# A change to a kernel

A Trainium2 kernel in raw Bass. Each change is traced through the code before it is run; then its result is given, and at the end why.

## The inputs

From the reference program:

~~~python
D_MODEL = 1024
BATCH = 1
SEQ = 2048
DEPTH = 1
DEC_BATCH = 1
DEC_SEQ = 64
PAST_LEN = 512
CHUNK = 64
QBLOCK = 128
HEAD_DIM = 64
N_HEADS = (D_MODEL // 2) // HEAD_DIM
N_KV_HEADS = 2
IDX_HEADS = 8
IDX_DIM = 32
TOPK_MAX = 256
MEM_TOKENS = 256
MEM_HEADS = 4
MEM_WIDTH = MEM_HEADS * HEAD_DIM
POOL_WIDTH = D_MODEL // 4
POOL_GROUPS = 4
POOL_WINDOWS = (2, 4, 8, 16)
POOL_HIST = 15
ATTN_WIDTH = N_HEADS * HEAD_DIM
MIX_WIDTH = POOL_WIDTH + ATTN_WIDTH + MEM_WIDTH
D_FF = 2816
CONV_W = 3
ROPE_THETA = 500000.0
ROT_DIM = HEAD_DIM // 4
IDX_ROT_DIM = IDX_DIM // 4
EPS = 1e-6
SPLITS = (POOL_WIDTH, N_HEADS * HEAD_DIM, N_KV_HEADS * HEAD_DIM, N_KV_HEADS * HEAD_DIM,
          IDX_HEADS * IDX_DIM, IDX_DIM, IDX_HEADS, MEM_WIDTH)
IN_WIDTH = sum(SPLITS)
kernel_name = "hybrid_pool_dsa_memory_streaming_step"
~~~

The reference program's inputs, by name, type and shape:

~~~text
x_prompt: float32 [1, 2048, 1024]
x_sample: float32 [1, 64, 1024]
mem_prompt: float32 [1, 256, 1024]
cache_k: float32 [1, 1, 512, 2, 64]
cache_v: float32 [1, 1, 512, 2, 64]
cache_kidx: float32 [1, 1, 512, 32]
cache_mem_k: float32 [1, 1, 256, 4, 64]
cache_mem_v: float32 [1, 1, 256, 4, 64]
state_pool: float32 [1, 1, 15, 256]
state_ffn_conv: float32 [1, 1, 2, 5632]
norm1: float32 [1, 1024]
w_in: float32 [1, 1024, 1576]
q_norm: float32 [1, 64]
k_norm: float32 [1, 64]
pool_w: float32 [1, 4, 64, 64]
pool_scale: float32 [1, 256]
mem_norm: float32 [1, 1024]
w_mem_k: float32 [1, 1024, 256]
w_mem_v: float32 [1, 1024, 256]
mem_q_norm: float32 [1, 64]
mem_k_norm: float32 [1, 64]
w_out: float32 [1, 1024, 1024]
norm2: float32 [1, 1024]
w_up: float32 [1, 1024, 5632]
conv_w: float32 [1, 3, 5632]
conv_b: float32 [1, 5632]
w_down: float32 [1, 2816, 1024]
~~~

## The kernel

This version passes the check below. Parts that the changes do not touch are left out, as marked.

~~~python
import math
import numpy as np
from contextlib import ExitStack
import concourse.bass as bass
import concourse.mybir as mybir
from concourse.alu_op_type import AluOpType as ALU
F32, F32R, I32 = mybir.dt.float32, mybir.dt.float32r, mybir.dt.int32
ACT = mybir.ActivationFunctionType
AX = mybir.AxisListType
P = 128
D, SEQ, TS, PAST = 1024, 2048, 64, 512
ROWS = SEQ + TS
KC = D // P
NB = SEQ // P
HD, NH, NKV = 64, 8, 2
GQ = NH // NKV
IH, ID = 8, 32
MT, MH = 256, 4
PW, PG, HIST = 256, 4, 15
WINDOWS = (2, 4, 8, 16)
FF = 2816
FT = FF // P
CHUNK = 64
EPS = 1e-6
U0, Q0, K0, V0, QI0, KI0, WI0, QM0, INW = 0, 256, 768, 896, 1024, 1280, 1312, 1320, 1576
RAW = 3
GROUPS = ((0, 512), (512, 1024), (1024, 1320), (1320, 1576))
LS = PAST + TS
TOPK_P, TOPK_S = min(256, SEQ // 4), min(256, LS // 4)
SLOT_Q, SLOT_QI, SLOT_QM, SLOT_K, SLOT_KI = 0, 8, 16, 20, 22
NSLOT = 23
# ... lines 32 to 35 left out
RING = 3
# ... lines 37 to 40 left out
    def __init__(self, eng, sem, done=0):
        self.eng, self.sem, self.done = eng, sem, done
    def step(self, instruction):
        instruction.then_inc(self.sem, 1)
        self.done = self.done + 1
        self.eng.wait_ge(self.sem, self.done)
RSQRT_SEED = 1597463007.0
def rsqrt(dve, st, r, v, t, signal=None):
    st.step(dve.tensor_scalar(r.bitcast(I32), v.bitcast(I32), -0.5, RSQRT_SEED, ALU.mult, ALU.add))
    for i in range(4):
        st.step(dve.tensor_tensor(t, r, r, ALU.mult))
        st.step(dve.scalar_tensor_tensor(t, t, -0.5, v, ALU.mult, ALU.mult))
        last = dve.scalar_tensor_tensor(r, t, 1.5, r, ALU.add, ALU.mult)
# ... lines 54 to 61 left out
class Pool_:
    def __init__(self, nc, ctx, tag):
        self.nc, self.ctx, self.tag = nc, ctx, tag
    def sb(self, name, shape, dt=F32):
        return self.ctx.enter_context(self.nc.sbuf_tensor(f"{self.tag}_{name}", shape, dt))
    def ps(self, name, shape, dt=F32):
        return self.ctx.enter_context(self.nc.psum_tensor(f"{self.tag}_{name}", shape, dt))
    def sem(self, name):
        return self.ctx.enter_context(self.nc.semaphore(f"{self.tag}_{name}"))
# ... lines 71 to 73 left out
        def _(pool):
            used = sorted(nc.released_uncleared_semaphores)
            assert used == list(range(used[0], used[-1] + 1))
            pool.sem_clear(range(used[0], used[-1] + 1))
def phase_memory(nc, t, keep):
    with ExitStack() as ctx:
        m = Pool_(nc, ctx, "mem")
        mem = m.sb("mem", [P, 2, D])
        wraw = m.sb("wraw", [P, KC, 512])
        whi, wlo = m.sb("whi", [P, KC, 512], F32R), m.sb("wlo", [P, KC, 512], F32R)
        gain = m.sb("gain", [P, KC])
# ... lines 85 to 88 left out
        junk = m.sb("junk", [P, D])
        ss, rs, tmp = m.sb("ss", [P, 2]), m.sb("rs", [P, 2]), m.sb("tmp", [P, 8])
        ssh, rsh = m.sb("ssh", [P, 8]), m.sb("rsh", [P, 8])
        xhi, xlo = m.sb("xhi", [P, KC, P], F32R), m.sb("xlo", [P, KC, P], F32R)
# ... lines 93 to 98 stand in the diff
        dve_steps, pool_steps, stored = m.sem("dve"), m.sem("pool"), m.sem("stored")
        ident = keep["ident"]
        LOADS = 11
        block = ctx.enter_context(nc.Block())
        @block.sync
        def _(sp):
# ... lines 105 to 117 left out
            for dst, src in loads:
                sp.dma_start(dst, src, allow_slow_non_contiguous=len(dst.shape) == 2).then_inc(loaded, 16)
# ... lines 120 to 126 stand in the diff
                    dst = t[name].rearrange("l b (m p) h d -> (l b m) p (h d)", p=P)[i]
                    sp.dma_start(dst, kv[:, i, 256 * n:256 * n + 256]).then_inc(stored, 16)
            sp.wait_ge(stored, 64)
        @block.gpsimd
        def _(pool):
            pool.memset(ident[:, :], 0.0).then_inc(pool_steps, 1)
            pool.wait_ge(pool_steps, 1)
            pool.affine_select(out=ident[:, :], in_=ident[:, :], compare_op=ALU.not_equal, fill=1.0, base=0,
                               pattern=[[-1, P]], channel_multiplier=1).then_inc(ident_ready, 1)
        @block.scalar
        def _(act):
            act.wait_ge(loaded, 16 * LOADS)
            for i in range(2):
                act.activation(junk[:, :], mem[:, i, :], ACT.Square, accum_out=ss[:, i:i + 1]).then_inc(squares, 1)
                act.wait_ge(squares, i + 1)
            for c in range(KC):
                act.activation(whi[:, c, :], wraw[:, c, :], ACT.Identity, scale=gain[:, c:c + 1]).then_inc(w_hi, 1)
            for i in range(2):
                act.wait_ge(xt, i + 1)
                if i:
                    act.wait_ge(product, i)
                for h in range(2):
                    ins = act.activation(xhi[:, 4 * h:4 * h + 4, :], ps_x[:, 512 * h:512 * h + 512].rearrange("p (c n) -> p c n", n=P), ACT.Copy)
                ins.then_inc(x_hi, 1)
        @block.tensor
        def _(pe):
            pe.wait_ge(ident_ready, 1)
            pe.wait_ge(loaded, 16 * LOADS)
            for i in range(2):
                if i:
                    pe.wait_ge(x_lo, i)
                for c in range(KC):
                    ins = pe.transpose(ps_x[:, P * c:P * c + P], mem[:, i, P * c:P * c + P], ident[:, :])
                ins.then_inc(xt, 1)
                pe.wait_ge(x_lo, i + 1)
                pe.wait_ge(w_lo, KC)
                for c in range(KC):
                    for n, (a, b) in enumerate(((xhi, whi), (xhi, wlo), (xlo, whi))):
                        ins = pe.matmul(ps_kv[:, i, :], a[:, c, :], b[:, c, :], start=(c == 0 and n == 0), stop=(c == KC - 1 and n == 2))
                ins.then_inc(product, 1)
            for g in range(7):
                pe.wait_ge(stacked, (1, 2, 3, 4, 5, 5, 6)[g])
                if g >= 2:
                    pe.wait_ge(kept, g - 1)
# ... lines 171 to 176 stand in the diff
            dve.wait_ge(squares, 2)
            st.step(dve.tensor_scalar(ss[:, :], ss[:, :], 1.0 / D, EPS, ALU.mult, ALU.add))
            rsqrt(dve, st, rs[:, :], ss[:, :], tmp[:, 0:2])
            for c in range(KC):
                dve.wait_ge(w_hi, c + 1)
                dve.scalar_tensor_tensor(wlo[:, c, :], wraw[:, c, :], gain[:, c:c + 1], whi[:, c, :].bitcast(F32),
                                         ALU.mult, ALU.subtract).then_inc(w_lo, 1)
# ... lines 184 to 206 left out
            for g in range(7):
                dve.wait_ge(turned, g + 1)
                src = ps_t[:, g % 2, :].rearrange("p (s n) -> p s n", n=P)
                if g < 4:
                    ins = dve.tensor_copy(keep["mkT"][:, g // 2, :, P * (g % 2):P * (g % 2) + P], src)
# ... lines 212 to 214 left out
                        ins = dve.tensor_copy(dst, ps_t[:, g % 2, :].rearrange("p (c h n) -> p h c n", h=NKV, n=P)[:, j])
# ... lines 216 to 221 stand in the diff
    last = dve.tensor_tensor(out[:, :, n:2 * n], x, out[:, :, 0:n].bitcast(F32), ALU.subtract)
    if signal is not None:
        last.then_inc(signal, 1)
def split_index(dve, st, out, x, key, signal=None):
    hi, lo = ((0, 2), (1, 3)) if key else ((0, 1), (2, 3))
    part = lambda n: out[:, :, ID * n:ID * n + ID]
    for n in hi:
        first = dve.tensor_copy(part(n), x)
    st.step(first)
    for n in lo:
# ... lines 232 to 237 stand in the diff
    with ExitStack() as ctx:
        m = Pool_(nc, ctx, "proj")
        wraw, w_loaded = keep["w_in"], keep["w_in_loaded"]
# ... lines 241 to 259 stand in the diff
        consts, gain_loaded = m.sem("consts"), m.sem("gain_loaded")
        w_hi, w_lo = m.sem("w_hi"), m.sem("w_lo")
# ... lines 262 to 265 left out
        heads_ready, turned, read_act = m.sem("heads_ready"), m.sem("turned"), m.sem("read_act")
        stored = [m.sem("stored0"), m.sem("stored1")]
        cleared, turned_stored, dve_steps, old_ready, pool_out = m.sem("cleared"), m.sem("turned_stored"), m.sem("dve"), m.sem("old_ready"), m.sem("pool_out")
        ident = keep["ident"]
# ... lines 270 to 315 left out
        block = ctx.enter_context(nc.Block())
        @block.sync
        def _(sp):
            def load_rows(n, u, T):
                sp.dma_start(x[0:T, u, :], xrows("x_prompt", "x_sample", "b (n p) d -> (b n) p d", n, T)).then_inc(x_loaded[u], 16)
            def load_rope(n, u, T):
                if T == P:
                    src = t["rope_table"][0:SEQ].rearrange("(n p) w -> n p w", p=P)[bass.ds(n, 1)].rearrange("n p w -> p (n w)")
                else:
                    src = t["rope_table"][PAST:LS]
# ... lines 326 to 334 stand in the diff
                (band0[:, :, :], t["band_first"].rearrange("g p n -> p g n")),
                (band_old[96:P, :, :], t["band_old"].rearrange("g p n -> p g n")),
                (u_old_s[P - HIST:P, :], t["state_pool"].rearrange("l b r w -> (l b r) w")),
# ... lines 338 to 340 left out
            ):
                sp.dma_start(dst, src, allow_slow_non_contiguous=len(dst.shape) == 2).then_inc(consts, 16)
# ... lines 343 to 362 left out
            def store_turned(n, u, T, i):
                sp.wait_ge(read_act, N_T * (n + 1))
                sp.dma_start(t["sT"][bass.ds(n, 1)].rearrange("n p (s w) -> p (n s) w", w=P)[:, :, 0:T], sT[:, :, 0:T].bitcast(F32)).then_inc(turned_stored, 16)
                at = bass.ds(n * P, P) if T == P else slice(SEQ, ROWS)
# ... lines 367 to 369 left out
                if isinstance(n, int) and n >= NB - 1:
                    name = "new_pool_prompt" if T == P else "new_pool_sample"
                    sp.dma_start(t[name].rearrange("l b r w -> (l b r) w"), pr[T - HIST:T, u, U0:Q0]).then_inc(pool_out, 16)
# ... lines 373 to 375 left out
            sp.wait_ge(stored[0], 16 * STORES * (NB // 2 + 1))
            sp.wait_ge(stored[1], 16 * STORES * (NB // 2))
            sp.wait_ge(turned_stored, 32 * (NB + 1))
            sp.wait_ge(pool_out, 32)
        @block.gpsimd
        def _(pool):
            pool.memset(pool_w[:, :, :], 0.0).then_inc(cleared, 1)
            pool.memset(u_old_s[:, :], 0.0).then_inc(cleared, 1)
        @block.scalar
        def _(act):
# ... lines 386 to 393 stand in the diff
                    ins = act.activation(xhi[:, 4 * h:4 * h + 4, 0:T], ps_x[:, 512 * h:512 * h + 512].rearrange("p (c n) -> p c n", n=P)[:, :, 0:T], ACT.Copy)
                ins.then_inc(x_hi, 1)
            def square(n, u, T, i):
                act.wait_ge(x_loaded[u], 16 * (i + 1))
                act.wait_ge(squares, n)
                act.activation(junk[0:T, :], x[0:T, u, :], ACT.Square, accum_out=ss[0:T, u:u + 1]).then_inc(squares, 1)
            def first_square(n, u, T, i):
                if isinstance(n, int) and n == 0:
# ... lines 402 to 407 stand in the diff
                    act.wait_ge(old_ready, n)
                for g, (a, b) in enumerate(GROUPS):
                    if g == 1 and not (isinstance(n, int) and n == NB):
                        square(n + 1, 1 - u, TS if isinstance(n, int) and n + 1 == NB else P, i + u)
                    if g == 3 and not (isinstance(n, int) and n == 0):
                        place_heads(n - 1, P)
                    act.wait_ge(product, 4 * n + g + 1)
                    act.activation(pr[0:T, u, a:b], ps_g[0:T, g, 0:b - a], ACT.Identity, scale=rs[0:T, u:u + 1]).then_inc(product_read, 1)
            def place_heads(n, T):
                act.wait_ge(turned_stored, 32 * n)
                for g in range(6):
                    k = min(4, NSLOT - 4 * g)
                    act.wait_ge(turned, N_T * n + g + 1)
                    src = ps_t[:, g % 2, :].rearrange("p (s n) -> p s n", n=P)[:, 0:k, 0:T]
                    act.activation(sT[:, 4 * g:4 * g + k, 0:T], src, ACT.Copy).then_inc(read_act, 1)
# ... lines 423 to 435 left out
        def _(pe):
# ... lines 437 to 465 left out
            def mix_pool(n, u, T, i):
# ... lines 467 to 471 left out
                first = isinstance(n, int) and n == 0
# ... lines 473 to 477 left out
                ins.then_inc(turned, 1)
# ... lines 479 to 481 left out
                ins.then_inc(turned, 1)
            pipeline(main=product_of, turn=turn, finish=mix_pool, loop=pe.Fori)
        @block.vector
        def _(dve):
            st = Steps(dve, dve_steps)
            st.step(dve.memset(u_old[:, :], 0.0))
            dve.memset(tmp[:, :], 0.0).then_inc(old_ready, 1)
# ... lines 489 to 495 stand in the diff
                st.step(dve.tensor_scalar(hgain[:, 10, :], hgain[:, 10, :], HD ** -0.5, None, ALU.mult))
# ... lines 497 to 508 left out
            def rotate(x1, x2, both, cos, sin, w):
# ... lines 510 to 514 left out
                last = dve.tensor_tensor(both, a, b, ALU.add)
# ... lines 516 to 553 left out
class Rows:
    def __init__(self, n):
# ... lines 556 to 560 left out
        self.keep = TOPK_S if self.sample else (TOPK_P if self.S > TOPK_P else 0)
        self.groups = [self.tiles[a:a + 4] for a in range(0, len(self.tiles), 4)]
        self.units = [self.segs[a:a + 2] for a in range(0, len(self.segs), 2)]
        self.at = SEQ if self.sample else P * n
BLOCKS = [Rows(n) for n in range(NB + 1)]
def phase_attend(nc, t, keep):
    with ExitStack() as ctx:
# ... lines 568 to 578 stand in the diff
        firsts, idle = m.sb("firsts", [P, 2, 9]), m.sb("idle", [P, 1])
        top, beyond = firsts[:, 0, 0:8], firsts[:, 1, :]
# ... lines 581 to 583 left out
        wanted = m.sb("wanted", [P, 8])
        ps_i, ps_l = m.ps("ps_i", [P, 512]), m.ps("ps_l", [P, 4, 512])
# ... lines 586 to 598 stand in the diff
        qi_loaded, index_keys_loaded = [m.sem("qi_loaded0"), m.sem("qi_loaded1")], m.sem("index_keys_loaded")
        tables_loaded, first_keys = m.sem("tables_loaded"), m.sem("first_keys")
        raw_scores, relu_ready, paired = m.sem("raw_scores"), m.sem("relu_ready"), m.sem("paired")
        seg_kept, scores_taken, pool_steps = m.sem("seg_kept"), m.sem("scores_taken"), m.sem("pool")
        logits, masked, exp_done = m.sem("logits"), m.sem("masked"), m.sem("exp_done")
        turned, copied, pv_done, rows_ready = m.sem("turned"), [m.sem("copied0"), m.sem("copied1")], m.sem("pv_done"), m.sem("rows_ready")
        stored, dve_steps, tie_steps, general_steps = m.sem("stored"), m.sem("dve"), m.sem("ties"), m.sem("general")
        ident = keep["ident"]
# ... lines 607 to 610 left out
        segs_before, units_before, groups_before = [0], [0], [0]
# ... lines 612 to 650 left out
        def copy_groups(act, b, h, between=None, exponentials=None):
            count = len(b.groups) if h < NH else 2
            for g in range(count):
# ... lines 654 to 676 left out
                for w, dst, src in pieces:
                    src = src.rearrange("p (s n) -> p s n", n=P)[:, :, 0:b.T]
# ... lines 679 to 684 left out
        block = ctx.enter_context(nc.Block())
        @block.sync
        def _(sp):
            sT = t["sT"].rearrange("n p (s w) -> s p n w", w=P)
# ... lines 689 to 698 left out
            def load_index(n):
# ... lines 700 to 704 left out
                src = t["sT"][n].rearrange("p (s w) -> p s w", w=P)
                sp.dma_start(qi[:, u, :, 0:b.T].bitcast(F32), src[:, SLOT_QI:SLOT_QI + IH, 0:b.T]).then_inc(qi_loaded[u], 16)
            def load(b):
# ... lines 708 to 710 left out
                src = t["sT"][b.n].rearrange("p (s w) -> p s w", w=P)
# ... lines 712 to 718 left out
            sp.dma_start(kiT[:, :].rearrange("p (n w) -> p n w", w=P).bitcast(F32), sT[SLOT_KI, :, 0:NB]).then_inc(index_keys_loaded, 16)
# ... lines 720 to 726 left out
            for b in BLOCKS:
# ... lines 728 to 730 left out
                    sp.wait_ge(copied[e], count)
# ... lines 732 to 738 stand in the diff
            def weigh(b, s, half):
                w = b.segs[s][1] - b.segs[s][0]
                group = 2 * (index_segs(b) + s) + half
                at = relu[0:b.T, group % RING, :, 0:w]
                pool.wait_ge(relu_ready, 4 * group + 4)
                weights = keep["w8"][0:b.T, b.n, 4 * half:4 * half + 4].unsqueeze(2).broadcast_to([b.T, 4, w])
                st.step(pool.tensor_tensor(at, at, weights, ALU.mult))
                return at
            for b in BLOCKS[2:]:
                for s, (lo, hi) in enumerate(b.segs):
                    first_four, last_four = weigh(b, s, 0), weigh(b, s, 1)
                    pool.tensor_tensor(last_four, first_four, last_four, ALU.add).then_inc(paired, 1)
                    pool.wait_ge(paired, index_segs(b) + s + 1)
                    st.step(pool.tensor_tensor(last_four[:, 0:2], last_four[:, 0:2], last_four[:, 2:4], ALU.add))
                    if s == 0 and b.n >= 4:
                        pool.wait_ge(scores_taken, b.n - 3)
                    pool.tensor_tensor(scores[0:b.T, b.n % 2, lo:hi], last_four[:, 0], last_four[:, 1], ALU.add).then_inc(seg_kept, 1)
            pool.wait_ge(seg_kept, segs_before[-1] - segs_before[2])
# ... lines 757 to 914 left out
        def _(dve):
            st = Steps(dve, dve_steps)
            def pick(b, part):
                T, S = b.T, b.S
# ... lines 919 to 977 left out
            def leave_out_rest(b, own):
                T, S = b.T, b.S
# ... lines 980 to 1046 left out
            def divide(b, q):
# ... lines 1048 to 1052 left out
                src = ps_o[0:T, :].rearrange("p (h d) -> p h d", d=P)
                dst = rows[0:T, 256 * q:256 * q + 256].rearrange("p (h d) -> p h d", d=HD)
                scale = inv[0:T, u, 4 * q:4 * q + 4].unsqueeze(2).broadcast_to([T, 4, HD])
# ... lines 1056 to 1080 left out
HALF = ROWS // 2
NS, SUB = 3, HALF // 3
PROMPT_1 = SEQ - HALF
EDGES = [(a, min(a + P, HALF)) for a in range(0, HALF, P)]
def first(i):
    return isinstance(i, int) and i == 0
# ... lines 1087 to 1096 left out
        steps.done = start + (count - (peel - 1)) * per
def row_tiles(ch, starts):
    tiles = []
    cuts = sorted(set(starts) | ({PROMPT_1} if ch else set()) | {HALF})
    for lo, hi in zip(cuts[:-1], cuts[1:]):
        for a in range(lo, hi, P):
            w = min(P, hi - a)
# ... lines 1104 to 1110 stand in the diff
        tiles = row_tiles(ch, [SUB * s for s in range(NS)])
        early = ch
        xs = m.sb("xs", [P, 2, len(tiles), P])
        sq, acc = m.sb("sq", [P, 2, HALF]), m.sb("acc", [P, HALF])
# ... lines 1115 to 1121 stand in the diff
        pool_steps, dve_steps = m.sem("pool"), m.sem("dve")
        block = ctx.enter_context(nc.Block())
        @block.sync
        def _(sp):
            def load(i):
# ... lines 1127 to 1136 stand in the diff
                    for r, (_, w, kind, row) in enumerate(tiles):
                        sp.dma_start(xs[0:w, u, r, :], t[f"x_{kind}"][0, row:row + w, bass.ds((2 * i + u) * P, P)]).then_inc(x_loaded[u], 16)
            iterations(sp, load, KC // 2, peel=2)
            for half in range(2):
                sp.wait_ge(w_lo[half], KC // 2 - early)
                sp.dma_start(raw_up[:, half, :, :], up_columns(t, half, 0)).then_inc(up_loaded[half], 16)
        @block.gpsimd
        def _(pool):
            st = Steps(pool, pool_steps)
            def split(hi, lo, raw, ready):
                st.step(pool.tensor_tensor(hi, raw, ones[:, 0:1].unsqueeze(1).broadcast_to([P, KC, P]), ALU.mult))
                pool.tensor_tensor(lo, raw, hi.bitcast(F32), ALU.subtract).then_inc(ready, 1)
            def body(i):
# ... lines 1150 to 1156 stand in the diff
            iterations(pool, body, KC // 2, steps=st, peel=2)
            for q in range(4):
                e, half = q // 2, q % 2
                pool.wait_ge(up_loaded[half], 16)
                if q >= 2:
                    pool.wait_ge(product[q - 2], KC // 2)
                split(up_hi[:, q], up_lo[:, q], raw_up[:, half, :, P * e:P * e + P], up_ready)
            pool.wait_ge(up_ready, 4)
        @block.tensor
        def _(pe):
            def columns(i):
                for u in range(2):
                    if not (first(i) and early):
                        pe.wait_ge(w_lo[u], i + 1 - early)
                    if not first(i):
                        pe.wait_ge(kept[u], i)
                    for k in range(KC):
                        pe.wait_ge(mix_lo, k + 1)
                        for n, (a, b) in enumerate(((whi, nhi), (whi, nlo), (wlo, nhi))):
                            for s in range(NS):
                                pe.matmul(ps_h[:, u, s, 0:SUB], a[:, u, k, :], b[:, k, SUB * s:SUB * s + SUB], start=(k == 0 and n == 0), stop=False)
                    pe.wait_ge(x_loaded[u], 16 * len(tiles) * (i + 1))
                    for r, (col, w, _, _) in enumerate(tiles):
                        s, o = col // SUB, col % SUB
                        ins = pe.matmul(ps_h[:, u, s, o:o + w], xs[0:w, u, r, :], ident[0:w, 0:w], start=False, stop=(o + w == SUB))
                    ins.then_inc(product[u], 1)
            iterations(pe, columns, KC // 2, peel=2)
            for u in range(2):
                pe.wait_ge(added[u], KC // 2)
            for j, (lo, hi) in enumerate(EDGES):
                ins = pe.matmul(ps_n[0:hi - lo, j:j + 1], acc[:, lo:hi], ones[:, 0:1], start=True, stop=True)
            ins.then_inc(summed, 1)
        @block.scalar
# ... lines 1190 to 1196 stand in the diff
                    act.wait_ge(product[u], i + 1)
                    if not first(i):
                        act.wait_ge(added[u], i)
                    src = ps_h[:, u, :, 0:SUB]
                    act.activation(sq[:, u, :].rearrange("p (s n) -> p s n", s=NS), src, ACT.Square)
                    act.activation(hT[:, bass.ds(2 * i + u, 1), :].rearrange("p c (s n) -> p (c s) n", s=NS), src, ACT.Copy).then_inc(kept[u], 1)
            iterations(act, keep, KC // 2)
        @block.vector
        def _(dve):
# ... lines 1206 to 1208 left out
            for k in range(KC):
                dve.wait_ge(mix_hi, k + 1)
# ... lines 1211 to 1226 left out
            for j in range(len(EDGES)):
                ins = dve.tensor_scalar(diag[:, j, :], ident[:, :], rs[:, j:j + 1], None, ALU.mult)
            ins.then_inc(scaled, 1)
            dve.wait_ge(scaled, 1)
def up_columns(t, half, it):
# ... lines 1232 to 1239 stand in the diff
        m = Pool_(nc, ctx, f"ffn{ch}")
        raw_down, gain = m.sb("raw_down", [P, 2, D]), m.sb("gain", [P, KC])
        down_hi, down_lo = m.sb("down_hi", [P, 2, D], F32R), m.sb("down_lo", [P, 2, D], F32R)
        a_hi, a_lo = m.sb("a_hi", [P, 2, HALF], F32R), m.sb("a_lo", [P, 2, HALF], F32R)
        up = m.sb("up", [P, HALF + 4])
        gv = m.sb("gv", [P, 2, HALF])
        idle = m.sb("idle", [P, 2])
        taps = m.sb("taps", [P, 8, 2])
# ... lines 1248 to 1250 left out
        tap_ready, convolved, gated, a_full, a_high, a_ready = (m.sem(n) for n in ("tap_ready", "convolved", "gated", "a_full", "a_high", "a_ready"))
# ... lines 1252 to 1254 left out
        mixed = [m.sem(f"mixed{k}") for k in range(KC)]
        wide = ps_u[:, 1, :, :].rearrange("p s n -> p (s n)")
        y_turned, y_kept, stored = m.sem("y_turned"), m.sem("y_kept"), [m.sem("stored0"), m.sem("stored1")]
        NIT = FT // 2
        runs = [(0, HALF, 2)] if ch == 0 else [(0, PROMPT_1, 2), (PROMPT_1, HALF, 4)]
        out_tiles = row_tiles(ch, [0])
        block = ctx.enter_context(nc.Block())
        @block.sync
        def _(sp):
            sp.dma_start(gain[:, :], t["norm2"].rearrange("l (c p) -> p (l c)", p=P), allow_slow_non_contiguous=True).then_inc(gain_loaded, 16)
            def load(it):
                if not first(it):
                    for half in range(2):
                        if not (isinstance(it, int) and it == 1):
                            sp.wait_ge(up_ready, 4 * it - 5 + half)
                        sp.dma_start(raw_up[:, half, :, :], up_columns(t, half, it)).then_inc(raw_loaded[half], 16)
                if not first(it):
                    sp.wait_ge(down_ready, it)
                sp.dma_start(raw_down[:, :, :], t["w_down"].rearrange("l (f p) d -> p (l f) d", p=P)[:, bass.ds(it * 2, 2), :]).then_inc(down_loaded, 16)
            iterations(sp, load, NIT, peel=2)
            if ch == 0:
                for u in range(2):
                    sp.wait_ge(up_ready, 4 * (NIT - 1) - 1 + u)
                    sp.dma_start(raw_up[:, u, :, 0:P], out_columns(t, u)).then_inc(raw_loaded[u], 16)
                sp.wait_ge(unit_done, 4 * NIT)
                load_mixed(sp, t, 1, nlo, mixed)
            for i, (_, w, kind, row) in enumerate(out_tiles):
                sp.wait_ge(y_kept, i + 1)
                sp.dma_start(t[f"y_{kind}"][0, row:row + w, :], gv[0:w, i % 2, 0:D]).then_inc(stored[i % 2], 16)
            sp.wait_ge(stored[0], 16 * ((len(out_tiles) + 1) // 2))
            sp.wait_ge(stored[1], 16 * (len(out_tiles) // 2))
            if ch == 0:
                for k in range(KC):
                    sp.wait_ge(mixed[k], 16)
        @block.gpsimd
        def _(pool):
# ... lines 1291 to 1310 left out
            for c in range(1, KC, 2):
                pool.wait_ge(n_hi, c + 1)
                pool.tensor_tensor(nlo[:, c, :], gv[:, c % 2, :], nhi[:, c, :].bitcast(F32), ALU.subtract).then_inc(n_lo[1], 1)
            iterations(pool, body, NIT, steps=st, peel=2)
            split_down(NIT - 1)
            if ch == 0:
# ... lines 1317 to 1322 stand in the diff
        def _(pe):
            def unit(it, q):
                half = q % 2
                if not first(it):
                    pe.wait_ge(up_ready, 4 * it + q - 3)
                if not (first(it) and q < 2):
# ... lines 1329 to 1372 left out
        def _(act):
            def body(it):
                act.wait_ge(tap_ready, it + 1)
                for q in range(4):
# ... lines 1377 to 1389 left out
                    act.activation(gv[:, half, :].rearrange("p (s n) -> p s n", s=NS), ps_u[:, half, :, 0:SUB], ACT.Identity,
                                   scale=taps[:, 4 + half, e:e + 1], bias=taps[:, 6 + half, e:e + 1]).then_inc(based, 1)
# ... lines 1392 to 1409 left out
        def _(dve):
# ... lines 1411 to 1443 left out
            def add(it):
                for j in range(KC * NS):
                    c, s = j // NS, j % NS
                    dve.wait_ge(partial[j % 2], it * (KC * NS // 2) + (j // 2 + 1))
                    at = hT[:, c, SUB * s:SUB * s + SUB]
                    dve.tensor_tensor(at, at, ps_d[:, j % 2, 0:SUB], ALU.add).then_inc(partial_read[j % 2], 1)
            dve.wait_ge(gain_loaded, 16)
            dve.wait_ge(spread, 1)
            for c in range(KC):
                if c >= 2:
                    dve.wait_ge(n_lo[c % 2], c // 2)
                dve.scalar_tensor_tensor(gv[:, c % 2, :], hT[:, c, :], gain[:, c:c + 1], wide[:, 0:HALF], ALU.mult, ALU.mult).then_inc(normed, 1)
                if c % 2:
                    dve.wait_ge(n_hi, c)
                    dve.tensor_tensor(nlo[:, c - 1, :], gv[:, 0, :], nhi[:, c - 1, :].bitcast(F32), ALU.subtract).then_inc(n_lo[0], 1)
            for u in range(2):
# ... lines 1460 to 1497 stand in the diff
        FU = 2 * FT
        rows = m.sb("rows", [2 * FU, 2, P])
        ps = m.ps("ps", [2 * FU, 2, 512])
        turned, kept, stored = m.sem("turned"), m.sem("kept"), m.sem("stored")
        block = ctx.enter_context(nc.Block())
        @block.tensor
        def _(pe):
            for n in range(2):
                pe.transpose(ps[:, n, 0:P], hist[n][:, :, :].rearrange("p j f -> p (j f)"), ident[:, :]).then_inc(turned, 1)
        @block.vector
        def _(dve):
            dve.wait_ge(turned, 2)
            dve.tensor_copy(rows[:, :, :], ps[:, :, 0:P]).then_inc(kept, 1)
        @block.sync
        def _(sp):
            sp.wait_ge(kept, 1)
            for n, kind in enumerate(("prompt", "sample")):
                sp.dma_start(t[f"new_conv_{kind}"].rearrange("l b j (f p) -> (l b j f) p", p=P), rows[:, n, :]).then_inc(stored, 16)
            sp.wait_ge(stored, 32)
OUTPUTS = (
# ... lines 1518 to 1520 left out
    ("new_pool_prompt", (1, 1, HIST, PW)), ("new_conv_prompt", (1, 1, 2, 2 * FF)),
    ("new_k_sample", (1, 1, TS, NKV, HD)), ("new_v_sample", (1, 1, TS, NKV, HD)), ("new_kidx_sample", (1, 1, TS, ID)),
    ("new_pool_sample", (1, 1, HIST, PW)), ("new_conv_sample", (1, 1, 2, 2 * FF)),
)
def program(nc, t):
    t["sT"] = nc.dram_tensor("scratch_sT", (NB + 1, P, NSLOT * P), F32).ap()
# ... lines 1527 to 1535 stand in the diff
                "mkT": k.sb("mkT", [P, 2, MH, MT], F32R),
# ... lines 1537 to 1564 stand in the diff
    lo, hi = -8.0, 8.0
    for _ in range(60):
# ... lines 1567 to 1569 left out
def constants():
# ... lines 1571 to 1579 left out
    band, first, old = [], [], []
# ... lines 1581 to 1609 left out
~~~

## The check

Each version is built for the chip and then run in the instruction-level simulator with its race detector on. The run must end, and the outputs must be finite and agree with the reference within bounds. A version can fail by a data race, a semaphore race, a deadlock, NaN or inf, wrong values, a read of memory that it has not written, or a refusal by the build. The simulator fills memory that was never written with NaN and refuses most reads of bytes that still belong to an earlier tile.

## Change 1, to the kernel above

~~~diff
--- before.py
+++ after.py
@@ -93,6 +93,10 @@
         kv = m.sb("kv", [P, 2, 512])
         stack = m.sb("stack", [P, 28, P], F32R)
         ps_x, ps_kv, ps_t = m.ps("ps_x", [P, D]), m.ps("ps_kv", [P, 2, 512]), m.ps("ps_t", [P, 2, 512])
+        FU = 2 * FT
+        ones, conv, hist = keep["conv"]
+        taps, before, ps_c = m.sb("taps", [P, 2, P]), m.sb("before", [2 * FU, P]), m.ps("ps_c", [P, 3, 2 * FU])
+        taps_loaded, taps_turned, taps_kept = m.sem("taps_loaded"), m.sem("taps_turned"), m.sem("taps_kept")
         loaded, ident_ready, w_hi, w_lo = m.sem("loaded"), m.sem("ident"), m.sem("w_hi"), m.sem("w_lo")
         squares, xt, x_hi, x_lo, product = m.sem("squares"), m.sem("xt"), m.sem("x_hi"), m.sem("x_lo"), m.sem("product")
         rstd_ready, kv_out, stacked, turned, kept = m.sem("rstd"), m.sem("kv_out"), m.sem("stacked"), m.sem("turned"), m.sem("kept")
@@ -120,7 +124,15 @@
             sp.dma_start(keep["pool_scale"][:, :], t["pool_scale"].rearrange("l (c p) -> p (l c)", p=P),
                          allow_slow_non_contiguous=True).then_inc(loaded, 16)
             for c in range(RAW):
-                sp.dma_start(keep["w_in"][:, c, :], w_in_tile(t, c)).then_inc(keep["w_in_loaded"][c], 16)
+                sp.dma_start(raw_chunk(keep, c), w_in_tile(t, c)).then_inc(keep["w_in_loaded"][c], 16)
+            src_w = t["conv_w"].rearrange("l j (f p) -> (l j f) p", p=P)
+            src_b = t["conv_b"].rearrange("l (f p) -> (l f) p", p=P)
+            sp.dma_start(taps[0:2 * FU, 0, :], src_w[0:2 * FU]).then_inc(taps_loaded, 16)
+            sp.dma_start(taps[0:FU, 1, :], src_w[2 * FU:3 * FU]).then_inc(taps_loaded, 16)
+            sp.dma_start(taps[FU:2 * FU, 1, :], src_b).then_inc(taps_loaded, 16)
+            sp.dma_start(before[:, :], t["state_ffn_conv"].rearrange("l b j (f p) -> (l b j f) p", p=P)).then_inc(taps_loaded, 16)
+            for c in range(RAW, KC):
+                sp.dma_start(raw_chunk(keep, c), w_in_tile(t, c)).then_inc(keep["w_in_loaded"][c], 16)
             for i in range(2):
                 sp.wait_ge(kv_out, i + 1)
                 for n, name in enumerate(("new_mem_k_prompt", "new_mem_v_prompt")):
@@ -171,6 +183,10 @@
                 for s in range(4):
                     ins = pe.transpose(ps_t[:, g % 2, P * s:P * s + P], stack[:, 4 * g + s, :].bitcast(F32), ident[:, :])
                 ins.then_inc(turned, 1)
+            pe.wait_ge(taps_loaded, 64)
+            for n in range(3):
+                src = before[:, :] if n == 2 else taps[0:2 * FU, n, :]
+                pe.transpose(ps_c[:, n, :], src, ident[0:2 * FU, 0:2 * FU]).then_inc(taps_turned, 1)
         @block.vector
         def _(dve):
             st = Steps(dve, dve_steps)
@@ -216,6 +232,13 @@
                 else:
                     ins = dve.tensor_copy(keep["kisT"][:, 0:512], ps_t[:, g % 2, :])
                 ins.then_inc(kept, 1)
+            dve.wait_ge(taps_turned, 3)
+            for n in range(2):
+                dve.tensor_copy(conv[:, 4 * n:4 * n + 4, :].rearrange("p j f -> p (j f)"), ps_c[:, n, :]).then_inc(taps_kept, 1)
+            dve.tensor_copy(hist[1][:, :, :].rearrange("p j f -> p (j f)"), ps_c[:, 2, :]).then_inc(taps_kept, 1)
+            dve.memset(hist[0][:, :, :], 0.0).then_inc(taps_kept, 1)
+            dve.memset(ones[:, :], 1.0).then_inc(taps_kept, 1)
+            dve.wait_ge(taps_kept, 5)
             dve.wait_ge(kept, 7)
 def split_rows(dve, st, out, x, n, signal=None):
     st.step(dve.tensor_copy(out[:, :, 0:n], x))
@@ -232,6 +255,10 @@
         last = dve.tensor_tensor(part(n), x, part(hi[0]).bitcast(F32), ALU.subtract)
     if signal is not None:
         last.then_inc(signal, 1)
+def raw_chunk(keep, c):
+    if c < RAW:
+        return keep["w_in"][:, c, :]
+    return keep["long"][:, INW * (c - RAW):INW * (c - RAW) + INW]
 def w_in_tile(t, c):
     return t["w_in"].rearrange("l (c p) n -> c p (l n)", p=P)[c]
 def phase_project(nc, t, keep):
@@ -241,19 +268,20 @@
         whi, wlo = m.sb("whi", [P, KC, INW], F32R), m.sb("wlo", [P, KC, INW], F32R)
         gain = m.sb("gain", [P, KC])
         hgain = m.sb("hgain", [P, 14, HD])
-        x = m.sb("x", [P, 2, D])
+        short, long = keep["short"], keep["long"]
+        x = short[:, 0:2 * D].rearrange("p (u n) -> p u n", u=2)
         rope = m.sb("rope", [P, 2, 48])
         xhi, xlo = m.sb("xhi", [P, KC, P], F32R), m.sb("xlo", [P, KC, P], F32R)
-        pr = m.sb("pr", [P, 2, INW])
-        qn = m.sb("qn", [P, 2, 14, HD])
+        pr = long[:, 0:2 * INW].rearrange("p (u n) -> p u n", u=2)
+        qn = long[:, 2 * INW:2 * INW + 28 * HD].rearrange("p (u h d) -> p u h d", u=2, d=HD)
         stack = wraw[:, :, :].rearrange("p a n -> p (a n)")[:, 0:NSLOT * P].rearrange("p (s n) -> p s n", n=P).bitcast(F32R)
-        sT = m.sb("sT", [P, NSLOT, P], F32R)
-        junk = m.sb("junk", [P, D], mybir.dt.bfloat16)
+        sT = long[:, 2 * INW + 28 * HD:2 * INW + 28 * HD + NSLOT * P].rearrange("p (s n) -> p s n", n=P).bitcast(F32R)
+        junk = long[:, 2 * INW + 28 * HD + NSLOT * P:2 * INW + 28 * HD + NSLOT * P + D // 2].bitcast(mybir.dt.bfloat16)
         rot = m.sb("rot", [P, 2, 10, 16])
         ss, rs, tmp = m.sb("ss", [P, 2]), m.sb("rs", [P, 2]), m.sb("tmp", [P, 16])
         ssh, rsh = m.sb("ssh", [P, 14]), m.sb("rsh", [P, 14])
-        u_old, u_old_s = m.sb("u_old", [P, PW]), m.sb("u_old_s", [P, PW])
-        band, band0, band_old = m.sb("band", [P, PG, P]), m.sb("band0", [P, PG, P]), m.sb("band_old", [P, PG, P])
+        u_old, u_old_s = (short[:, at:at + PW] for at in (2 * D, 2 * D + PW))
+        band, band0, band_old = (short[:, 2 * D + 2 * PW + at * PG * P:2 * D + 2 * PW + (at + 1) * PG * P].rearrange("p (g n) -> p g n", n=P) for at in range(3))
         pool_w = m.sb("pool_w", [P, 2, P])
         zT, poolT = m.sb("zT", [P, 2, P]), m.sb("poolT", [P, 2, P])
         ps_x, ps_g, ps_t = m.ps("ps_x", [P, D]), m.ps("ps_g", [P, 4, 512]), m.ps("ps_t", [P, 2, 512])
@@ -326,9 +354,6 @@
                 sp.dma_start(rope[0:T, u, :], src).then_inc(rope_loaded[u], 16)
             load_rows(0, 0, P)
             sp.dma_start(gain[:, :], t["norm1"].rearrange("l (c p) -> p (l c)", p=P), allow_slow_non_contiguous=True).then_inc(gain_loaded, 16)
-            for c in range(RAW, KC):
-                sp.wait_ge(w_lo, c - RAW + 1)
-                sp.dma_start(wraw[:, c % RAW, :], w_in_tile(t, c)).then_inc(w_loaded[c % RAW], 16)
             sp.wait_ge(cleared, 2)
             for dst, src in (
                 (band[:, :, :], t["band"].rearrange("g p n -> p g n")),
@@ -386,8 +411,8 @@
             def split_weights():
                 act.wait_ge(gain_loaded, 16)
                 for c in range(KC):
-                    act.wait_ge(w_loaded[c % RAW], 16 * (c // RAW + 1))
-                    act.activation(whi[:, c, :], wraw[:, c % RAW, :], ACT.Identity, scale=gain[:, c:c + 1]).then_inc(w_hi, 1)
+                    act.wait_ge(w_loaded[c], 16)
+                    act.activation(whi[:, c, :], raw_chunk(keep, c), ACT.Identity, scale=gain[:, c:c + 1]).then_inc(w_hi, 1)
             def turn(n, u, T, i):
                 act.wait_ge(xt, n + 1)
                 for h in range(2):
@@ -402,6 +427,8 @@
                     square(n, u, T, i)
             def scale(n, u, T, i):
                 act.wait_ge(rstd, n + 1)
+                if isinstance(n, int) and n == 0:
+                    act.wait_ge(w_lo, KC)
                 if not (isinstance(n, int) and n < 2):
                     act.wait_ge(stored[u], 16 * STORES * i)
                     act.wait_ge(turned, N_T * (n - 1))
@@ -489,7 +516,7 @@
             def split_weights():
                 for c in range(KC):
                     dve.wait_ge(w_hi, c + 1)
-                    dve.scalar_tensor_tensor(wlo[:, c, :], wraw[:, c % RAW, :], gain[:, c:c + 1], whi[:, c, :].bitcast(F32),
+                    dve.scalar_tensor_tensor(wlo[:, c, :], raw_chunk(keep, c), gain[:, c:c + 1], whi[:, c, :].bitcast(F32),
                                              ALU.mult, ALU.subtract).then_inc(w_lo, 1)
                 dve.wait_ge(consts, 16 * NCONST)
                 st.step(dve.tensor_scalar(hgain[:, 0, :], hgain[:, 0, :], HD ** -0.5, None, ALU.mult))
@@ -568,11 +595,12 @@
         m = Pool_(nc, ctx, "att")
         kT, kiT = m.sb("kT", [P, NKV, SEQ], F32R), m.sb("kiT", [P, SEQ], F32R)
         v = m.sb("v", [P, NB, NKV * HD])
+        long, qi_at = keep["long"], RING * 4 * 512
         qi = m.sb("qi", [P, 2, IH, P], F32R)
         qa = m.sb("qa", [P, 2, 12, P], F32R)
         qb = m.sb("qb", [P, 2, 12, P], F32R)
-        relu = m.sb("relu", [P, RING, 4, 512])
-        scores, work = m.sb("scores", [P, 2, SEQ]), m.sb("work", [P, SEQ])
+        relu = long[:, 0:qi_at].rearrange("p (r h n) -> p r h n", r=RING, n=512)
+        scores, work = keep["short"].rearrange("p (u n) -> p u n", u=2), m.sb("work", [P, SEQ])
         mask = m.sb("mask", [P, 2, SEQ])
         probs = m.sb("probs", [P, 3, SEQ])
         pT = m.sb("pT", [P, 2, NB, P])
@@ -586,13 +614,13 @@
         stats, moments, sigma = m.sb("stats", [P, 4, 6]), m.sb("moments", [P, 2]), m.sb("sigma", [P, 1])
         quantiles, back = m.sb("quantiles", [P, NB + 1]), m.sb("back", [P, 1])
         signs, minus = m.sb("signs", [P, HALVINGS + 1]), m.sb("minus", [P, HALVINGS + 1])
-        sign_junk = m.sb("sign_junk", [P, SEQ], mybir.dt.bfloat16)
+        sign_junk = long[:, qi_at:qi_at + SEQ // 2].bitcast(mybir.dt.bfloat16)
         point_ready, signs_summed = m.sem("point_ready"), m.sem("signs_summed")
         bound, above, place = m.sb("bound", [P, 1]), m.sb("above", [P, 1]), m.sb("place", [P, 1])
         failed, failedT, failures = m.sb("failed", [P, 32]), m.sb("failedT", [P, 32]), m.sb("failures", [P, 1], I32)
         peaks, neg = m.sb("peaks", [P, 2, 1]), m.sb("neg", [P, 2, 12])
         sums, inv = m.sb("sums", [P, 2, 12]), m.sb("inv", [P, 2, 12])
-        rows = m.sb("rows", [P, 768])
+        rows = long[:, KC * HALF - 768:KC * HALF]
         rowsT = m.sb("rowsT", [P, 6, P])
         ps_p, ps_o = m.ps("ps_p", [P, 2, 512]), m.ps("ps_o", [P, 512])
         keys_loaded, q_loaded = m.sem("keys_loaded"), [m.sem("q_loaded0"), m.sem("q_loaded1")]
@@ -732,7 +760,16 @@
                 sp.dma_start(t["mixT"][PW:D, b.at:b.at + b.T].rearrange("(c p) n -> p c n", p=P), rowsT[:, :, 0:b.T]).then_inc(stored, 16)
                 if b.n + 2 <= NB:
                     load(BLOCKS[b.n + 2])
+                if b.n == NB - 1:
+                    sp.wait_ge(scores_taken, NB - 1)
+                    sp.wait_ge(seg_kept, segs_before[-1] - segs_before[2])
+                    sp.wait_ge(stored, 16 * (HALF // P + 1))
+                    nlo, raw_up, feed = keep["feed"]
+                    load_mixed(sp, t, 0, nlo, feed["mixed"], range(KC - 1))
+                    for u in range(2):
+                        sp.dma_start(raw_up[:, u, :, 0:P], out_columns(t, u)).then_inc(feed["w"][u], 16)
             sp.wait_ge(stored, 16 * len(BLOCKS))
+            load_mixed(sp, t, 0, keep["feed"][0], keep["feed"][2]["mixed"], range(KC - 1, KC))
         @block.gpsimd
         def _(pool):
             st = Steps(pool, pool_steps)
@@ -1104,7 +1141,7 @@
             sample = ch == 1 and a >= PROMPT_1
             tiles.append((a, w, "sample" if sample else "prompt", a - PROMPT_1 if sample else HALF * ch + a))
     return tiles
-def phase_mix(nc, t, ch, ident, ones, hT, nhi, nlo, raw_up, up_hi, up_lo, diag):
+def phase_mix(nc, t, ch, ident, ones, hT, nhi, nlo, raw_up, up_hi, up_lo, diag, begun):
     with ExitStack() as ctx:
         m = Pool_(nc, ctx, f"mix{ch}")
         whi, wlo = up_hi[:, 2:4], up_lo[:, 2:4]
@@ -1115,7 +1152,7 @@
         ss, rs, tmp = m.sb("ss", [P, len(EDGES)]), m.sb("rs", [P, len(EDGES)]), m.sb("tmp", [P, len(EDGES)])
         ps_h, ps_n = m.ps("ps_h", [P, 2, NS, 512]), m.ps("ps_n", [P, 512])
         pair = lambda name: [m.sem(f"{name}{u}") for u in range(2)]
-        mixed, mix_hi, mix_lo = [m.sem(f"mixed{k}") for k in range(KC)], m.sem("mix_hi"), m.sem("mix_lo")
+        mix_hi, mix_lo = m.sem("mix_hi"), m.sem("mix_lo")
         up_loaded, up_ready = [m.sem("up_loaded0"), m.sem("up_loaded1")], m.sem("up_ready")
         w_loaded, x_loaded, w_lo, product, kept, added = (pair(n) for n in ("w_loaded", "x_loaded", "w_lo", "product", "kept", "added"))
         summed, scaled = m.sem("summed"), m.sem("scaled")
@@ -1127,10 +1164,8 @@
                 for u in range(2):
                     if not (first(i) or early and isinstance(i, int) and i == 1):
                         sp.wait_ge(w_lo[u], i - early)
-                    if not (first(i) and early):
+                    if not first(i):
                         sp.dma_start(raw_up[:, u, :, 0:P], out_columns(t, 2 * i + u)).then_inc(w_loaded[u], 16)
-                if first(i) and ch == 0:
-                    load_mixed(sp, t, ch, nlo, mixed)
                 for u in range(2):
                     if not first(i):
                         sp.wait_ge(product[u], i)
@@ -1150,7 +1185,10 @@
                 if first(i) and early:
                     return
                 for u in range(2):
-                    pool.wait_ge(w_loaded[u], 16 * (i + 1 - early))
+                    if first(i):
+                        pool.wait_ge(begun["w"][u], 16)
+                    else:
+                        pool.wait_ge(w_loaded[u], 16 * i)
                     if not first(i):
                         pool.wait_ge(product[u], i)
                     split(whi[:, u], wlo[:, u], raw_up[:, u, :, 0:P], w_lo[u])
@@ -1190,7 +1228,7 @@
         def _(act):
             for k in range(KC):
                 if ch == 0:
-                    act.wait_ge(mixed[k], 16)
+                    act.wait_ge(begun["mixed"][k], 16)
                 act.activation(nhi[:, k, :], nlo[:, k, :].bitcast(F32), ACT.Copy).then_inc(mix_hi, 1)
             def keep(i):
                 for u in range(2):
@@ -1232,8 +1270,8 @@
     return t["w_up"].rearrange("l (c p) (h n) -> p (l h) c n", p=P, h=2)[:, half, :, bass.ds(it * (2 * P), 2 * P)]
 def out_columns(t, i):
     return t["w_out"].rearrange("l (c p) n -> p (l c) n", p=P)[:, :, bass.ds(i * P, P)]
-def load_mixed(sp, t, ch, nlo, mixed):
-    for k in range(KC):
+def load_mixed(sp, t, ch, nlo, mixed, chunks=range(KC)):
+    for k in chunks:
         sp.dma_start(nlo[:, k, :].bitcast(F32), t["mixT"][P * k:P * k + P, HALF * ch:HALF * ch + HALF]).then_inc(mixed[k], 16)
 def phase_feed(nc, t, ch, ident, ones, hT, nhi, nlo, raw_up, up_hi, up_lo, diag, conv, hist):
     with ExitStack() as ctx:
@@ -1317,6 +1355,7 @@
                 for u in range(2):
                     pool.wait_ge(raw_loaded[u], 16 * NIT)
                     pool.wait_ge(unit_done, 4 * NIT)
+                    pool.wait_ge(a_ready, 2 * NIT)
                     split(up_hi[:, 2 + u], up_lo[:, 2 + u], raw_up[:, u, :, 0:P], up_ready)
                 pool.wait_ge(up_ready, 4 * NIT - 2)
         @block.tensor
@@ -1460,38 +1499,6 @@
                 dve.memset(idle[:, u:u + 1], 0.0).then_inc(partial_read[u], 1)
             iterations(dve, body, NIT, steps=st)
             add(NIT - 1)
-def load_conv(nc, t, ident, ones, conv, hist):
-    with ExitStack() as ctx:
-        m = Pool_(nc, ctx, "conv")
-        FU = 2 * FT
-        rows = m.sb("rows", [P, 2, P])
-        before = m.sb("before", [2 * FU, P])
-        ps = m.ps("ps", [P, 3, 512])
-        loaded, turned, done = m.sem("loaded"), m.sem("turned"), m.sem("done")
-        block = ctx.enter_context(nc.Block())
-        src_w = t["conv_w"].rearrange("l j (f p) -> (l j f) p", p=P)
-        src_b = t["conv_b"].rearrange("l (f p) -> (l f) p", p=P)
-        @block.sync
-        def _(sp):
-            sp.dma_start(rows[0:2 * FU, 0, :], src_w[0:2 * FU]).then_inc(loaded, 16)
-            sp.dma_start(rows[0:FU, 1, :], src_w[2 * FU:3 * FU]).then_inc(loaded, 16)
-            sp.dma_start(rows[FU:2 * FU, 1, :], src_b).then_inc(loaded, 16)
-            sp.dma_start(before[:, :], t["state_ffn_conv"].rearrange("l b j (f p) -> (l b j f) p", p=P)).then_inc(loaded, 16)
-        @block.tensor
-        def _(pe):
-            pe.wait_ge(loaded, 64)
-            for n in range(3):
-                src = before[:, :] if n == 2 else rows[0:2 * FU, n, :]
-                pe.transpose(ps[:, n, 0:2 * FU], src, ident[0:2 * FU, 0:2 * FU]).then_inc(turned, 1)
-        @block.vector
-        def _(dve):
-            dve.wait_ge(turned, 3)
-            for n in range(2):
-                dve.tensor_copy(conv[:, 4 * n:4 * n + 4, :].rearrange("p j f -> p (j f)"), ps[:, n, 0:2 * FU]).then_inc(done, 1)
-            dve.tensor_copy(hist[1][:, :, :].rearrange("p j f -> p (j f)"), ps[:, 2, 0:2 * FU]).then_inc(done, 1)
-            dve.memset(hist[0][:, :, :], 0.0).then_inc(done, 1)
-            dve.memset(ones[:, :], 1.0).then_inc(done, 1)
-            dve.wait_ge(done, 5)
 def store_conv(nc, t, ident, hist):
     with ExitStack() as ctx:
         m = Pool_(nc, ctx, "tail")
@@ -1527,9 +1534,18 @@
     t["mixT"] = nc.dram_tensor("scratch_mixT", (D, ROWS), F32).ap()
     with ExitStack() as ctx:
         ident = ctx.enter_context(nc.sbuf_tensor("ident", [P, P], F32))
+        f = Pool_(nc, ctx, "feed")
+        ones = f.sb("ones", [P, P])
+        conv = f.sb("conv", [P, 8, FT])
+        hist = [f.sb(f"hist{n}", [P, 2, 2 * FT]) for n in range(2)]
+        early = {"mixed": [f.sem(f"mixed{k}") for k in range(KC)], "w": [f.sem("w0"), f.sem("w1")]}
+        with ExitStack() as place:
+            p = Pool_(nc, place, "feed")
+            nlo, raw_up = p.sb("nlo", [P, KC, HALF], F32R), p.sb("raw_up", [P, 2, KC, 2 * P])
         with ExitStack() as attention:
             k = Pool_(nc, attention, "keep")
             keep = {
+                "long": k.sb("long", [P, KC * HALF]), "short": k.sb("short", [P, 4 * KC * P]),
                 "ident": ident,
                 "ksT": k.sb("ksT", [P, NKV, LS], F32R), "kisT": k.sb("kisT", [P, LS], F32R),
                 "vs": k.sb("vs", [P, 5, NKV * HD]),
@@ -1537,28 +1553,25 @@
                 "mv": k.sb("mv", [P, 2, 2, MH * HD]),
                 "w8": k.sb("w8", [P, NB + 1, IH]),
                 "pool_scale": k.sb("pool_scale", [P, 2]),
+                "feed": (nlo, raw_up, early),
+                "conv": (ones, conv, hist),
             }
             with ExitStack() as weights:
                 w = Pool_(nc, weights, "w")
-                keep.update(w_in=w.sb("in", [P, RAW, INW]), w_in_loaded=[w.sem(f"in_loaded{c}") for c in range(RAW)])
+                keep.update(w_in=w.sb("in", [P, RAW, INW]), w_in_loaded=[w.sem(f"in_loaded{c}") for c in range(KC)])
                 phase_memory(nc, t, keep)
                 phase_project(nc, t, keep)
             phase_attend(nc, t, keep)
         clear_semaphores(nc)
-        f = Pool_(nc, ctx, "feed")
+        f.sb("nlo_place", [P, KC, HALF]), f.sb("raw_up_place", [P, 2, KC, 2 * P])
         hT = f.sb("hT", [P, KC, HALF])
-        nhi, nlo = f.sb("nhi", [P, KC, HALF], F32R), f.sb("nlo", [P, KC, HALF], F32R)
-        ones = f.sb("ones", [P, P])
-        conv = f.sb("conv", [P, 8, FT])
-        hist = [f.sb(f"hist{n}", [P, 2, 2 * FT]) for n in range(2)]
-        load_conv(nc, t, ident, ones, conv, hist)
-        raw_up = f.sb("raw_up", [P, 2, KC, 2 * P])
+        nhi = f.sb("nhi", [P, KC, HALF], F32R)
         up_hi, up_lo = f.sb("up_hi", [P, 4, KC, P], F32R), f.sb("up_lo", [P, 4, KC, P], F32R)
         diag = f.sb("diag", [P, len(EDGES), P])
         for ch in range(2):
             if ch:
                 clear_semaphores(nc)
-            phase_mix(nc, t, ch, ident, ones, hT, nhi, nlo, raw_up, up_hi, up_lo, diag)
+            phase_mix(nc, t, ch, ident, ones, hT, nhi, nlo, raw_up, up_hi, up_lo, diag, early)
             phase_feed(nc, t, ch, ident, ones, hT, nhi, nlo, raw_up, up_hi, up_lo, diag, conv, hist)
         store_conv(nc, t, ident, hist)
 def normal_quantile(share):
~~~

### Trace

1. The hunks in order.
 - Memory phase: adds `taps`, `before`, `ps_c` and three semaphores. `sp` loads the conv rows and w_in chunks 3..7 through `raw_chunk`. PE gains three transposes, DVE five writes.
 - Project: `x`, `u_old`, `u_old_s` and the bands become views of `short`. `pr`, `qn`, `sT` and `junk` become views of `long`. The ring reload of weights goes, and `scale` gains `wait_ge(w_lo, KC)`.
 - Attend: `relu`, `sign_junk` and `rows` go into `long`, `scores` into `short`. `sp` prefetches into `nlo` and `raw_up`.
 - Mix: takes `begun` semaphores and drops the first loads.
 - Feed: adds one `a_ready` wait.
 - `load_conv` is removed, and `program` reorders the allocation.

2. Placement. `place` closes before `attention` opens, so `long` takes the bytes of `nlo` (8*1056 = 8448 words, 33792 B). `short` takes those of `raw_up` (2*8*256 = 4096 words = 4*KC*P, 16384 B). After attention, `nlo_place` and `raw_up_place` take the same two sizes first, so `hT` lands above them. The old handles therefore still name reserved bytes.

3. View bounds. Raw chunks end at 5*1576 = 7880 words. `pr` is 0..3152, `qn` ..4944, `sT` ..7888 and `junk` ..8400, below 8448. In `short`: x ..2048, the two u_old ..2560, bands ..4096, exact. In attend: relu 0..6144, sign_junk ..7168, rows 7680..8448. `scores` needs 4096, exact.

4. Could project overwrite a raw chunk before it is split? `square` for row 0 may run early, but junk starts at 7888, past 7880. `pr` is written by ACT in `scale`, which at n=0 waits `w_lo` 8, the last DVE split. `qn` comes from `pr`, and `sT` from transposes later still. Every read of chunks 3..7 precedes them. DVE reaches w_lo 8 from w_hi 8, which ACT produces from the eight `w_loaded[c]`, 16 each, all issued in the memory phase. No wait cycle is visible.

5. Project space is tight, so in bytes: whi+wlo 100864; w_in 18912; long and short 50176; ident, ones, conv, hist 2432; ksT 4608, kisT 2304, vs 2560, mkT 8192, mv 4096, w8 544, pool_scale 8. Running total 194696. Then gain 32, hgain 3584, rope 384, xhi/xlo 8192, rot 1280, small ones 192, pool_w 1024, zT/poolT 2048: 211432. The Trainium skill's SBUF page leaves about 208 KiB beside the DMA scratch. Margin is about 1,400 B, more than rounding of a few small tensors takes.

6. Attend space: named large tensors 134144, keep plus feed 74920, giving 209064, and roughly 1.2 KB of small ones. Lines 581 to 583 are left out, so the total cannot be closed; about 2.6 KB remains. Growth against the old version is 3968 B.

7. Memory phase conv. `src_w` has 3*44 = 132 rows: 0..88 go to taps slot 0, 88..132 to slot 1 rows 0..44, bias to rows 44..88. Four DMAs give 64, the value waited for, with nothing later on that semaphore. Each transpose is [88,128] to [128,88] with ident [88,88]. `ps_c` is 1056 B in one bank; ps_x, ps_kv and ps_t take six, so seven banks. DVE reads after `taps_turned` 3, so no PE write meets a DVE read there. Destinations are 4*22 = 88 and 2*44 = 88 wide. `taps_kept` reaches 5. `ones`, `conv` and `hist` all get their writers before mix and feed.

8. Prefetch at b.n = 15. Are mixT columns 0..1055 stored? They need blocks 0..8, and the wait is 16*9. Could later stores fill that count early? `rowsT` is a single buffer whose next write must follow the previous store, so the stores should be serial; the waiting line is in omitted text. Pool rows of mixT come from project, which ends with `turned_stored` at 32*17.

9. Which bytes does the prefetch hit? Chunks 0..6 are long 0..7392: relu and sign_junk, not rows. Chunk 7 (7392..8448) holds rows and is loaded only after `stored` 16*17, after the last rows were transposed. For relu, `seg_kept` at its full count follows the last Pool read. For scores, blocks 2..16 are fifteen, so `scores_taken` 15 is the last; Pool already overwrites a slot on that signal (b.n=4 waits 1).

10. Is sign_junk idle by `scores_taken` 15? Its ACT write belongs to the sign sums over a block's scores, and DVE consumes them by `signs_summed` before picking. The increment's line is left out. As Pool may overwrite scores on that signal, ACT's reading of scores must be over by it, if those sums read scores.

11. Does waiting for block 16's pick inside `sp` at b=15 hang? Block 16's `load` was issued at b=14 (`b.n + 2`), and nothing printed for the pick needs a later DMA. Index loads are in omitted lines. DVE's pick of 16 can run ahead of its output.

12. Mix. ch 0: i=0 splits on `begun["w"][u]` 16; i=1 loads after w_lo 1 and Pool waits w_loaded 16*1; i=3 gives 48. ch 1 (early = 1): i=0 returns; i=1 loads with no w_lo wait, and Pool waits 16, equal to the old 16*(1+1-1). `mixed[k]` gets one increment of 16 and is waited for only at ch 0.

13. Semaphore clearing. `early` semaphores belong to `ctx` and are allocated before the others, so they are never released and the remaining released range stays contiguous. Prefetch DMAs in flight across `clear_semaphores` signal only these, so no clear meets their increments.

14. Feed's `a_ready` 2*NIT = 22: a_hi and a_lo have two halves per iteration, 11 iterations. The increments are in omitted lines. The last a's depend on units already covered by `unit_done` 44, not on the splits behind this wait.

15. Weighing. The riskiest new access is the prefetch DMA into `long` and `short` while attention still runs, closed by `scores_taken` 15 and `seg_kept` at its full count, with chunk 7 held for the last store. A residual risk is sign_junk against that DMA, then space in attend. The printed lines show no fault; the forecast is a pass.

Verdict before the run: it passes the check (chance of passing: 75 in 100).

### Result

The version passed the check. It also gave the right result on a Trainium2 chip.

## Why change 1 passed

A near version read memory that it had not written, or went out of bounds:

~~~text
RuntimeError: Attempt to read data for sbuf tensor feed_nlo (id: 95) accessed memory that's potentially conflicting with
  - keep_long (line 66, 
~~~

From that version to this one (the hunks that bear on the fault; one other is left out):

~~~diff
--- before.py
+++ after.py
@@ -765,11 +765,10 @@
                     sp.wait_ge(seg_kept, segs_before[-1] - segs_before[2])
                     sp.wait_ge(stored, 16 * (HALF // P + 1))
-                    feed = keep["feed"]
-                    load_mixed(sp, t, 0, long.rearrange("p (k n) -> p k n", n=HALF), feed["mixed"], range(KC - 1))
+                    nlo, raw_up, feed = keep["feed"]
+                    load_mixed(sp, t, 0, nlo, feed["mixed"], range(KC - 1))
                     for u in range(2):
-                        tile = keep["short"].rearrange("p (u c n) -> p u c n", u=2, n=2 * P)[:, u, :, 0:P]
-                        sp.dma_start(tile, out_columns(t, u)).then_inc(feed["w"][u], 16)
+                        sp.dma_start(raw_up[:, u, :, 0:P], out_columns(t, u)).then_inc(feed["w"][u], 16)
             sp.wait_ge(stored, 16 * len(BLOCKS))
-            load_mixed(sp, t, 0, long.rearrange("p (k n) -> p k n", n=HALF), keep["feed"]["mixed"], range(KC - 1, KC))
+            load_mixed(sp, t, 0, keep["feed"][0], keep["feed"][2]["mixed"], range(KC - 1, KC))
         @block.gpsimd
         def _(pool):
@@ -1272,7 +1271,7 @@
 def out_columns(t, i):
     return t["w_out"].rearrange("l (c p) n -> p (l c) n", p=P)[:, :, bass.ds(i * P, P)]
-def load_mixed(sp, t, ch, mix, mixed, chunks=range(KC)):
+def load_mixed(sp, t, ch, nlo, mixed, chunks=range(KC)):
     for k in chunks:
-        sp.dma_start(mix[:, k, :], t["mixT"][P * k:P * k + P, HALF * ch:HALF * ch + HALF]).then_inc(mixed[k], 16)
+        sp.dma_start(nlo[:, k, :].bitcast(F32), t["mixT"][P * k:P * k + P, HALF * ch:HALF * ch + HALF]).then_inc(mixed[k], 16)
 def phase_feed(nc, t, ch, ident, ones, hT, nhi, nlo, raw_up, up_hi, up_lo, diag, conv, hist):
     with ExitStack() as ctx:
@@ -1541,4 +1540,7 @@
         hist = [f.sb(f"hist{n}", [P, 2, 2 * FT]) for n in range(2)]
         early = {"mixed": [f.sem(f"mixed{k}") for k in range(KC)], "w": [f.sem("w0"), f.sem("w1")]}
+        with ExitStack() as place:
+            p = Pool_(nc, place, "feed")
+            nlo, raw_up = p.sb("nlo", [P, KC, HALF], F32R), p.sb("raw_up", [P, 2, KC, 2 * P])
         with ExitStack() as attention:
             k = Pool_(nc, attention, "keep")
@@ -1552,5 +1554,5 @@
                 "w8": k.sb("w8", [P, NB + 1, IH]),
                 "pool_scale": k.sb("pool_scale", [P, 2]),
-                "feed": early,
+                "feed": (nlo, raw_up, early),
                 "conv": (ones, conv, hist),
             }
@@ -1562,5 +1564,5 @@
             phase_attend(nc, t, keep)
         clear_semaphores(nc)
-        nlo, raw_up = f.sb("nlo", [P, KC, HALF], F32R), f.sb("raw_up", [P, 2, KC, 2 * P])
+        f.sb("nlo_place", [P, KC, HALF]), f.sb("raw_up_place", [P, 2, KC, 2 * P])
         hT = f.sb("hT", [P, KC, HALF])
         nhi = f.sb("nhi", [P, KC, HALF], F32R)
~~~

The riskiest place is the prefetch from attention, whose data must land in bytes still owned by `long` and `short` and be read later by the mix phase as `nlo` and `raw_up`.

Addresses: `place` opens and closes before `attention`, so `nlo` (8*1056 words, 33792 B) and `long` share bytes, as do `raw_up` and `short` (4096 words each). `nlo_place` and `raw_up_place` then hold those bytes while `hT` goes above.

Names: `load_mixed` writes `nlo[:, k, :].bitcast(F32)` and `out_columns` goes to `raw_up[:, u, :, 0:P]`, the very handles mix reads. The near version wrote the same data through `long.rearrange(...)` and `keep["short"]`, then created `nlo` after attention. Its message names a `feed_nlo` access that conflicts with `keep_long`: bytes last written under another tensor's name. That rule comes from the message and the check, not from a skill page. A chip run of the near version: not run.

Time: `scores_taken` at `NB - 1` = 15, `seg_kept` at its full count, and chunk 7 held until `stored` 16*17 keep the DMA off live attention data.

The trace in hindsight. Steps 2 and 9 were needed but did not decide it alone: equal offsets and sizes, and waits before the prefetch. Step 1 noted that the prefetch goes into `nlo` and `raw_up`, and step 2 that the old handles still name reserved bytes. The trace never asked whether the simulator would refuse the same bytes written under another tensor's name, which is what the near version failed on.

Steps 6, 8, 10, 11 and 14 rested on left-out lines: the attend space total, the wait before `rowsT` is rewritten, the place of the `scores_taken` increment, the index loads, and the `a_ready` increments. The pass settles that space suffices and that no wait hangs. On ordering it shows only that the race detector found nothing in the simulator; the chip run gave the right result.

To carry over. When a prefetch fills bytes that one tensor owns now and another owns later, check that the write goes through the handle the later phase reads, that both have the same offset and size, and that the old owner's last accesses are waited for.
